# A change to a kernel

A Trainium2 kernel in Tile. Each change is traced through the code before it is run; then its result is given, and at the end why.

## The inputs

From the reference program:

~~~python
D_MODEL = 1024
BATCH = 1
SEQ = 256
DEPTH = 2
RWKV_HEADS = 8
RWKV_HEAD_DIM = 64
RWKV_WIDTH = RWKV_HEADS * RWKV_HEAD_DIM
DECAY_LORA = 64
AAA_LORA = 64
GATE_LORA = 128
RWKV_GN_EPS = 64e-5
RWKV_COLS = 3 * RWKV_WIDTH + DECAY_LORA + AAA_LORA + GATE_LORA
CONF_WIDTH = 256
CONF_CONV_WIDTH = 31
CONF_COLS = 2 * CONF_WIDTH
SHORT_WIDTH = 256
SHORT_CONV_WIDTH = 3
SHORT_COLS = 3 * SHORT_WIDTH
N_BRANCHES = 3
GATE_COLS = N_BRANCHES * D_MODEL
IN_COLS = RWKV_COLS + CONF_COLS + SHORT_COLS + GATE_COLS
D_FF = 2816
N_EXPERTS = 8
TOP_K = 2
EXPERT_FF = 2816
MOE_BLOCK = 256
LN_EPS = 1e-5
kernel_name = "hybrid_rwkv7_conformer_shortconv_moe_deepnorm"
~~~

The reference program's inputs, by name, type and shape:

~~~text
x: float32 [1, 256, 1024]
w_in: float32 [2, 1024, 6144]
rwkv_mu: float32 [2, 1792]
rwkv_w0: float32 [2, 512]
rwkv_w2: float32 [2, 64, 512]
rwkv_a0: float32 [2, 512]
rwkv_a2: float32 [2, 64, 512]
rwkv_g2: float32 [2, 128, 512]
rwkv_k_k: float32 [2, 512]
rwkv_k_a: float32 [2, 512]
rwkv_r_k: float32 [2, 8, 64]
rwkv_ln_g: float32 [2, 512]
rwkv_ln_b: float32 [2, 512]
rwkv_w_o: float32 [2, 512, 1024]
conf_dw: float32 [2, 31, 256]
conf_dw_b: float32 [2, 256]
conf_ln_g: float32 [2, 256]
conf_ln_b: float32 [2, 256]
conf_w_o: float32 [2, 256, 1024]
short_dw: float32 [2, 3, 256]
short_w_o: float32 [2, 256, 1024]
w_out: float32 [2, 1024, 1024]
ln1_g: float32 [2, 1024]
ln1_b: float32 [2, 1024]
ffn_w_gate: float32 [1, 1024, 2816]
ffn_w_up: float32 [1, 1024, 2816]
ffn_w_down: float32 [1, 2816, 1024]
moe_router: float32 [1, 1024, 8]
moe_w_gate: float32 [1, 8, 1024, 2816]
moe_w_up: float32 [1, 8, 1024, 2816]
moe_w_down: float32 [1, 8, 2816, 1024]
ln2_g: float32 [2, 1024]
ln2_b: float32 [2, 1024]
~~~

## The kernel

This version passes the check below. Parts that the changes do not touch are left out, as marked.

~~~python
import math
from contextlib import ExitStack
import numpy as np
import concourse.bass as bass
import concourse.bacc as bacc
import concourse.tile as tile
from concourse import mybir
from concourse.bass_utils import run_bass_kernel_spmd
F32 = mybir.dt.float32
F32R = mybir.dt.float32r
U32 = mybir.dt.uint32
I32 = mybir.dt.int32
AF = mybir.ActivationFunctionType
OP = mybir.AluOpType
AX = mybir.AxisListType
PSUM = bass.MemoryType.PSUM
D = 1024
T = 256
DEPTH = 2
NH = 8
CH = 4
FF = 2816
NE = 8
NJ = FF // 256
ALPHA = (2.0 * DEPTH) ** 0.25
LN_EPS = 1e-5
GN_EPS = 64e-5
EDEC = math.exp(-0.5)
R0, K0, V0, WA, PG, CF, SH, GT0 = 0, 4, 8, 12, 13, 14, 18, 24
PROJ_A = [(WA, PG), (K0, K0 + 1), (K0 + 2, K0 + 3), (R0, R0 + 1), (R0 + 2, R0 + 3),
          (V0, V0 + 1), (V0 + 2, V0 + 3)]
PROJ_B = [(CF, CF + 2), (CF + 1, CF + 3)]
PROJ_C = [(SH + 2, SH + 4), (SH + 3, SH + 5), (SH, SH + 1)]
PROJ_G = [(GT0 + 8 + n, GT0 + 16 + n) for n in range(8)]
PROJ_GA = [(GT0 + 2 * n, GT0 + 2 * n + 1) for n in range(4)]
RING, HL = 3, 3
CUT = (360,)
R2 = (2, 6), (3, 6)
STEPS = 1, 1, 1, 15
BIG = 4
LIMITS = 128, 64
LAG = 2
SPLITS = 3, 4, 3, 2, 3
PAR = {}
# ... lines 45 to 49 left out
NPAR = _n
# ... lines 51 to 54 left out
    def proj(w, pairs):
        for a, b in pairs:
            u = np.stack([w[:, c * 128:(c + 1) * 128].reshape(8, 128, 128) for c in (a, b)])
            units.append(u.transpose(2, 0, 1, 3).reshape(128, 2048))
    def outs(w, kt):
        n = 16 // kt
        u = w.reshape(kt, 128, 8 // n, n, 128).transpose(2, 1, 3, 0, 4)
        for g in range(8 // n):
            units.append(u[g].reshape(128, 2048))
    def rows(w):
        k = w.shape[0] // 256
        u = w.reshape(k, 2, 128, 1024).transpose(0, 2, 1, 3)
        for g in range(k):
            units.append(u[g].reshape(128, 2048))
# ... lines 69 to 99 left out
    def cm(a):
        return a.reshape(-1, 128).T
# ... lines 102 to 119 left out
class Net:
    A_TAGS = ("a", "Pi", "QR", "XV", "r", "k", "kk", "v", "RH")
    def __init__(self, ctx, tc, A, out, dbg=None, stop=None):
# ... lines 123 to 126 left out
        self.cst = ctx.enter_context(tc.tile_pool(name="cst", bufs=1))
        self.act = ctx.enter_context(tc.tile_pool(name="act", bufs=1))
        self.ring = ctx.enter_context(tc.tile_pool(name="ring", bufs=RING))
        self.hl = ctx.enter_context(tc.tile_pool(name="hl", bufs=HL))
        self.psA = ctx.enter_context(tc.tile_pool(name="psA", bufs=3, space=PSUM))
        self.psB = ctx.enter_context(tc.tile_pool(name="psB", bufs=5, space=PSUM))
# ... lines 133 to 137 left out
    def dump(self, name, ap):
        if name in self.dbg:
            self.nc.sync.dma_start(self.dbg[name], ap)
    def pa(self):
        return self.psA.tile([128, 512], F32, name="pa")
    def pb(self):
        return self.psB.tile([128, 512], F32, name="pb")
    def fetch(self, src=None):
# ... lines 146 to 149 left out
        raw = pool.tile([128, 2048], F32, name=name)
# ... lines 151 to 159 left out
    def pick(self, pools, i):
        i %= sum(n for _, n in pools)
        for p, n in pools:
            if i < n:
                return p
            i -= n
    def split(self, src):
        pool = self.pick(self.hls, self.nhl)
        self.nhl += 1
        with ExitStack() as es:
            for n, ins in self.gates:
                if self.nhl > n:
                    es.enter_context(self.tc.issue_after(ins.ins))
            hi = pool.tile([128, 1024], F32R, name="hi")
            self.nc.scalar.copy(hi, src)
            lo = pool.tile([128, 1024], F32R, name="lo")
            self.nc.vector.tensor_sub(lo, src, hi)
        return hi, lo
    def halves(self):
        raw = self.fetch()
        for h in range(2):
            yield self.split(raw[:, h * 1024:(h + 1) * 1024])
    def mm3(self, out, lh, ll, rh, rl, start, stop):
        mm = self.nc.tensor.matmul
        mm(out, lhsT=lh, rhs=rh, start=start, stop=False)
        mm(out, lhsT=lh, rhs=rl, start=False, stop=False)
        mm(out, lhsT=ll, rhs=rh, start=False, stop=stop)
    def after(self, n, ins):
        self.gates.append((self.nhl + n, ins))
    def hold(self, m, dve, act, n):
        if m:
            self.after(n, dve)
            self.after(n, act[1])
    def stt(self, out, a, s, b, op0=OP.mult, op1=OP.add):
        return self.nc.vector.scalar_tensor_tensor(out, a, s, b, op0=op0, op1=op1)
    def hilo(self, pool, src, shape, name, bufs=None):
        hi = pool.tile(shape, F32R, name=name + "h", bufs=bufs)
        lo = pool.tile(shape, F32R, name=name + "l", bufs=bufs)
        self.nc.scalar.copy(hi, src)
        self.nc.vector.tensor_sub(lo, src, hi)
        return hi, lo
    def constants(self):
        with self.tc.tile_pool(name="tmpc", bufs=1, side="right") as tp:
            self.constants_(tp)
    def constants_(self, tp):
        nc, cst, A = self.nc, self.cst, self.A
        jp = tp.tile([128, 128], I32, name="jp")
        nc.gpsimd.iota(jp, pattern=[[1, 128]], base=0, channel_multiplier=-1)
        self.ident = cst.tile([128, 128], F32, name="ident")
        nc.vector.tensor_scalar(self.ident, jp, 0.0, None, op0=OP.is_equal)
        self.upper = cst.tile([128, 128], F32, name="upper")
        nc.vector.tensor_scalar(self.upper, jp, 0.0, None, op0=OP.is_ge)
        ti = tp.tile([128, 128], I32, name="ti")
        nc.gpsimd.iota(ti, pattern=[[0, 2], [1, 64]], base=0, channel_multiplier=0)
        si = tp.tile([128, 1], I32, name="si")
        nc.gpsimd.iota(si, pattern=[[0, 1]], base=0, channel_multiplier=1)
        tf = tp.tile([128, 128], F32, name="tf")
        nc.vector.tensor_copy(tf, ti)
        pf = tp.tile([128, 1], F32, name="pf")
        nc.vector.tensor_copy(pf, si)
        half = tp.tile([128, 1], F32, name="half")
        nc.vector.tensor_scalar(half, pf, 64.0, None, op0=OP.is_ge)
        sf = tp.tile([128, 1], F32, name="sf")
        self.stt(sf, half, -64.0, pf)
        mask = self.mc.tile([128, 128], F32, name="mask")
# ... lines 225 to 227 left out
        sb = tp.tile([128, 1], F32, name="sb")
        ci = tp.tile([128, 1], I32, name="ci")
# ... lines 230 to 232 left out
        tb = tp.tile([128, 64], F32, name="tb")
        tbi = tp.tile([128, 64], I32, name="tbi")
        nc.gpsimd.iota(tbi, pattern=[[1, 4], [0, 16]], base=0, channel_multiplier=0)
        nc.vector.tensor_copy(tb, tbi)
        m1 = self.mc.tile([128, 64], F32, name="m1")
        m2 = self.mc.tile([128, 64], F32, name="m2")
        s2 = tp.tile([128, 1], F32, name="s2")
        t2 = tp.tile([128, 64], F32, name="t2")
# ... lines 241 to 246 left out
        self.od = self.mc.tile([128, 1], F32, name="od")
        nc.vector.tensor_single_scalar(ci, si, 1, op=OP.bitwise_and)
        nc.vector.tensor_copy(self.od, ci)
        self.ev = self.mc.tile([128, 1], F32, name="ev")
        nc.vector.tensor_scalar(self.ev, self.od, -1.0, 1.0, op0=OP.mult, op1=OP.add)
        self.nev = self.mc.tile([128, 1], F32, name="nev")
        nc.vector.tensor_scalar(self.nev, self.ev, -1.0, None, op0=OP.mult)
        eyei = tp.tile([128, 256], I32, name="eyei")
        nc.gpsimd.iota(eyei, pattern=[[1, 16], [-1, 16]], base=0, channel_multiplier=0)
        self.eye = self.mc.tile([128, 16, 16], F32, name="eye")
        nc.vector.tensor_scalar(self.eye.rearrange("p a b -> p (a b)"), eyei, 0.0, None, op0=OP.is_equal)
        self.bd = self.mc.tile([128, 128], F32, name="bd")
# ... lines 259 to 261 left out
        self.bdm = self.mc.tile([128, 128], F32, name="bdm")
        nc.vector.tensor_scalar(self.bdm, self.bd, 1.0 / 64.0, None, op0=OP.mult)
        self.hs = self.mc.tile([128, 4, 8], F32, name="hs")
# ... lines 265 to 268 left out
        self.hsm = self.mc.tile([128, 4, 8], F32, name="hsm")
        nc.vector.tensor_scalar(self.hsm, self.hs, 1.0 / 64.0, None, op0=OP.mult)
        pt = self.pb()
        self.hsT = self.mc.tile([8, 4, 128], F32, name="hsT")
# ... lines 273 to 275 left out
        self.onc = self.mc.tile([128, 128], F32, name="onc")
        nc.vector.memset(self.onc, 1.0 / 256.0)
        self.rst = self.mc.tile([128, 256], F32, name="rst")
        nc.vector.memset(self.rst, 1.0)
        nc.vector.memset(self.rst.rearrange("p (c t) -> p c t", t=64)[:, :, 0:1], 0.0)
        self.Sbd = [self.mc.tile([128, 4, 2, 64], F32, name=f"Sbd{i}") for i in range(2)]
        for t in self.Sbd:
            nc.vector.memset(t, 0.0)
        self.eps = cst.tile([128, 2], F32, name="eps")
        nc.vector.memset(self.eps[:, 0:1], LN_EPS)
        nc.vector.memset(self.eps[:, 1:2], GN_EPS)
    def params(self):
        nc = self.nc
        self.par = self.mc.tile([128, DEPTH, NPAR], F32, name="par")
        nc.gpsimd.dma_start(self.par, self.A["par"])
        self.omu = self.mc.tile([128, DEPTH, 18], F32, name="omu")
        nc.vector.tensor_scalar(self.omu[:, :, 0:14], self.par[:, :, 0:14], -1.0, 1.0, op0=OP.mult, op1=OP.add)
        ka = PAR["k_a"][0]
        nc.vector.tensor_scalar(self.omu[:, :, 14:18], self.par[:, :, ka:ka + 4], -1.0, 1.0, op0=OP.mult, op1=OP.add)
    def p(self, l, name, i):
        c = PAR[name][0] + i
        return self.par[:, l, c:c + 1]
    def start(self):
        nc, A = self.nc, self.A
        raw = self.ring.tile([128, 2048], F32, name="raw")
        w = A["wst"][0]
        self.unit = 1
        with self.tc.tile_pool(name="xin", bufs=1) as xp:
            xf = xp.tile([128, 8, T], F32, name="xf")
# ... lines 305 to 309 left out
            self.xTh = self.act.tile([128, 8, T], F32R, name="xTh")
            self.xTl = self.act.tile([128, 8, T], F32R, name="xTl")
# ... lines 312 to 316 left out
    def proj(self, region, hl):
        hi, lo = hl
        for k in range(8):
            s = slice(k * 128, (k + 1) * 128)
            self.mm3(region, hi[:, s], lo[:, s], self.xTh[:, k], self.xTl[:, k], k == 0, k == 7)
    def proj2(self):
        ps = self.pa()
        first, self.first = self.first, None
        for c, hl in enumerate(first or self.halves()):
            self.proj(ps[:, c * 256:(c + 1) * 256], hl)
        return ps
    def proj2_steps(self):
        ps = self.pa()
        for c, hl in enumerate(self.halves()):
            self.proj(ps[:, c * 256:(c + 1) * 256], hl)
            yield
        return ps
    def mixer(self, l):
        nc, tc = self.nc, self.tc
        other = self.fill(l)
        def step(n=1):
            for _ in range(n):
                next(other, None)
        W, WA_ = self.rwb, self.rw
        def t4(name, dt=F32, bufs=None):
            return (WA_ if name in self.A_TAGS else W).tile([128, 4, T], dt, name=name, bufs=bufs)
        dst = {"r": t4("r"), "k": t4("k"), "v": t4("v")}
        wa = W.tile([128, T], F32, name="Ls")
        pg = W.tile([128, T], F32, name="Tm")
        def shifted(ps, ct):
            t = W.tile([128, T], F32, name="sh", bufs=2)
            nc.gpsimd.memset(t[:, 0:1], 0.0)
            nc.scalar.activation(t[:, 1:T], ps[:, 0:T - 1], AF.Copy, scale=self.p(l, "mu", ct))
            o = wa if ct == WA else pg if ct == PG else dst["rkv"[ct // 4]][:, ct % 4, :]
            self.stt(o, ps, self.omu[:, l, ct:ct + 1], t)
        a = t4("a")
        P = W.tile([128, 16, 65], F32, name="P")
# ... lines 354 to 388 left out
        for pair in PROJ_A:
            ps = self.proj2()
            if pair[0] == WA:
                lora = self.ring.tile([128, 2048], F32, name="raw")[:, 0:1024]
# ... lines 393 to 405 left out
        kk = t4("kk")
# ... lines 407 to 410 left out
        ps = self.pb()
        for i in range(4):
            nc.tensor.matmul(ps[0:8, 0:T], lhsT=self.hs[:, i], rhs=sq[:, i], start=i == 0, stop=i == 3)
        d2 = W.tile([8, T], F32, name="d2")
        nc.vector.tensor_scalar(d2, ps[0:8, 0:T], 1e-24, None, op0=OP.max)
        nc.vector.reciprocal(d2, d2)
        QR = WA_.tile([128, 4, CH, 2, 64], F32, name="QR")
        BK = [W.tile([128, 4, 2, 64], F32, name="BK", bufs=5) for _ in range(CH)]
        c4 = "p a (c t) -> p a c t"
        Pv = P.rearrange("p (a c) t -> p a c t", c=CH)
        for i in range(4):
            t = W.tile([128, T], F32, name="sh", bufs=2)
# ... lines 423 to 442 left out
        PC = W.tile([128, 4, CH], F32, name="PC")
# ... lines 444 to 447 left out
        XV = WA_.tile([128, CH, NH, 64], F32, name="XV")
# ... lines 449 to 465 left out
        M = W.tile([128, 2, 2, NH, 128], F32, name="M")
# ... lines 467 to 476 left out
        for c in range(CH):
# ... lines 478 to 480 left out
            BKt.append(W.tile([128, NH, 64], F32, name="BK", bufs=5))
# ... lines 482 to 484 left out
        y = WA_.tile([128, 16, 32], F32, name="kk")
# ... lines 486 to 490 left out
        Ls = W.tile([128, 16, 16], F32, name="Ls")
        self.stt(Ls, y[:, :, 0:16], self.nev, y[:, :, 16:32], OP.mult, OP.subtract)
        Tm = W.tile([128, 16, 16], F32, name="Tm")
        nc.vector.tensor_copy(Tm, self.eye)
        tmp = W.tile([128, 256], F32, name="tmpT")
# ... lines 496 to 500 left out
        TT = WA_.tile([128, 16, 64], F32, name="r")
        TN = WA_.tile([128, 16, 64], F32, name="k")
        nc.gpsimd.memset(TT, 0.0)
        nc.gpsimd.memset(TN, 0.0)
        for dstT, view in ((TT, "p t s -> p t s"), (TN, "p t s -> p s t")):
            E = WA_.tile([128, 16, 2, 16], F32, name="RH")
# ... lines 507 to 514 left out
        LT = []
        for n, m in (("a", self.m1), ("Pi", self.m2)):
            Lt = WA_.tile([128, 16, 64], F32, name=n)
# ... lines 518 to 522 left out
        def behind(n):
            with tc.issue_after(last[-1].ins):
                step(n)
        def sysmm(lhsT, rhs):
            out = []
            for b in range(2):
                ps = self.pb()
                for s in (slice(0, 64), slice(64, 128)):
                    for n in range(8):
                        ins = nc.tensor.matmul(ps[s, n * 64:(n + 1) * 64], lhsT=lhsT[s, 8 * b + n],
                                               rhs=rhs[s, 8 * b + n], start=True, stop=True)
                out.append(ps.rearrange("p (n t) -> p n t", n=8))
            last.append(ins)
            return out
        U = W.tile([128, 16, 64], F32, name="tmp", bufs=2)
        for b, ps in enumerate(sysmm(LT[0], TN)):
# ... lines 539 to 548 left out
        U = W.tile([128, 16, 64], F32, name="tmp", bufs=2)
        for b, ps in enumerate(sysmm(LT[1], TN)):
# ... lines 551 to 558 left out
        O = t4("P")
        S = None
        for c in range(CH):
# ... lines 562 to 573 left out
            RH = WA_.tile([128, NH, 64], F32, name="RH")
# ... lines 575 to 610 left out
            S = Sn
# ... lines 612 to 622 left out
        ps = self.pb()
        for i in range(4):
            nc.tensor.matmul(ps[0:8, 0:T], lhsT=self.hsm[:, i], rhs=sq[:, i], start=i == 0, stop=i == 3)
        rs = W.tile([8, T], F32, name="d2")
# ... lines 627 to 646 left out
    def x_old(self, l):
        self.xo = []
        for m, n in enumerate(("r", "k")):
            t = self.rw.tile([128, D], F32, name=n)
            self.nc.gpsimd.dma_start(t, (self.A["xtok"] if l == 0 else self.xsave)[m])
            self.xo.append(t)
    def fill(self, l):
        nc, tc = self.nc, self.tc
        self.ybc = self.act.tile([128, 8, T], F32, name="ybc")
        yc = self.act.tile([128, 8, T], F32, name="ga")
        with tc.tile_pool(name="fl", bufs=1) as W:
            u = W.tile([128, 2, T + 30], F32, name="u")
            nc.gpsimd.memset(u[:, :, 0:30], 0.0)
            for i, pair in enumerate(PROJ_B):
                ps = yield from self.proj2_steps()
                sg = W.tile([128, T], F32, name="sg", bufs=2)
                nc.scalar.activation(sg, ps[:, T:2 * T], AF.Sigmoid)
                nc.vector.tensor_mul(u[:, i, 30:], ps[:, 0:T], sg)
            z = W.tile([128, 2, T + 2], F32, name="z")
            nc.gpsimd.memset(z[:, :, 0:2], 0.0)
            sy = W.tile([128, 2, T], F32, name="sy")
            for i, pair in enumerate(PROJ_C):
                ps = yield from self.proj2_steps()
                if i < 2:
                    sg = W.tile([128, T], F32, name="sg", bufs=2)
# ... lines 672 to 683 left out
            cv = W.tile([128, 2, T], F32, name="cv")
# ... lines 685 to 693 left out
            sq = W.tile([128, 2, T], F32, name="sy")
# ... lines 695 to 700 left out
            rs = W.tile([128, T], F32, name="sg", bufs=2)
# ... lines 702 to 724 left out
        self.ga = self.act.tile([128, 8, T], F32, name="ga")
# ... lines 726 to 728 left out
    def merge(self, l):
        nc = self.nc
        mh = self.rw.tile([128, 8, T], F32R, name="QR")
        ml = self.rw.tile([128, 8, T], F32R, name="XV")
        for g in range(2):
            raw = self.fetch()
            for hn in range(2):
# ... lines 736 to 744 left out
                t = self.rw.tile([128, 2, T], F32, name="RH")
# ... lines 746 to 749 left out
        self.acc = [self.pb() for _ in range(4)]
# ... lines 751 to 758 left out
    def out_mm(self, lh, ll, hl, m, k, last, ns=(0, 1)):
        for n in ns:
            s = slice(n * 512, (n + 1) * 512)
            self.mm3(self.acc[2 * m + n], lh, ll, hl[0][:, s], hl[1][:, s], k == 0, k == last)
    def ln_rows(self, idx, pool, names=("lnG", "lnB")):
        G = pool.tile([128, D], F32, name=names[0])
        B = pool.tile([128, D], F32, name=names[1])
        self.row_load(G, idx, 0)
        self.row_load(B, idx, 1)
        return G, B
    def row_load(self, t, idx, j):
        row = self.A["lnp"][idx, j]
        self.nc.gpsimd.dma_start(t, bass.AP(tensor=row.tensor, offset=row.offset, ap=[[0, 128], [1, D]]))
    def norm(self, m, src, G, B, out=None):
# ... lines 773 to 775 left out
        st = cst.tile([128, 2, 6], F32, name="st", bufs=2)
# ... lines 777 to 781 left out
        mv = cst.tile([128, 2], F32, name="mv", bufs=2)
        nc.vector.bn_aggr(mv, st)
        rs = cst.tile([128, 1], F32, name="rs", bufs=2)
# ... lines 785 to 793 left out
    def to_T(self, m, dst=None):
        nc = self.nc
        if dst is None:
            if m == 0:
                self.xTh = self.act.tile([128, 8, T], F32R, name="xTh")
                self.xTl = self.act.tile([128, 8, T], F32R, name="xTl")
            c = slice(m * 128, (m + 1) * 128)
            dst = self.xTh[:, :, c], self.xTl[:, :, c]
        ins = []
# ... lines 803 to 815 left out
    def ffn(self, l, W):
        nc = self.nc
        self.acc = None
        def down(m, j, hh, hl2, wd, ns=(0, 1)):
            for f in range(2):
                s = slice(m * 128, (m + 1) * 128)
                self.out_mm(hh[:, f, s], hl2[:, f, s], wd[f], m, 2 * j + f, 2 * NJ - 1, ns)
        todo = []
        for j in range(NJ):
            hh = W.tile([128, 2, T], F32R, name="hh", bufs=3)
            hl2 = W.tile([128, 2, T], F32R, name="hl2", bufs=3)
            for f in range(2):
                ps = self.proj2()
                sg = W.tile([128, T], F32, name="fs", bufs=2)
# ... lines 830 to 845 left out
    def route_consts(self):
        nc, C = self.nc, self.cst
        self.rt = C.tile([128, 8, NE], F32, name="rt")
        nc.gpsimd.dma_start(self.rt, self.A["router"])
        it = C.tile([128, 128], I32, name="it")
        nc.gpsimd.iota(it, pattern=[[1, 128]], base=0, channel_multiplier=0)
        self.io8 = C.tile([128, NE], F32, name="io8")
        nc.vector.tensor_copy(self.io8, it[:, 0:NE])
        self.slot = C.tile([128, 128], F32, name="slot")
        nc.vector.tensor_scalar(self.slot, it, 1.0, None, op0=OP.add)
        self.ones = C.tile([128, 128], F32, name="ones")
        nc.vector.memset(self.ones, 1.0)
        self.identr = C.tile([128, 128], F32R, name="identr")
        nc.vector.tensor_copy(self.identr, self.ident)
        self.slot2 = C.tile([128, 128], F32, name="slot2")
        nc.vector.tensor_copy(self.slot2[:, 0:64], self.slot[:, 0:64])
        nc.vector.tensor_copy(self.slot2[:, 64:128], self.slot[:, 0:64])
        self.fold = C.tile([128, 64], F32, name="fold")
        nc.vector.tensor_add(self.fold, self.ident[:, 0:64], self.ident[:, 64:128])
        self.tie = C.tile([128, NE], F32, name="tie")
        nc.vector.tensor_scalar(self.tie, self.io8, -1.0, float(NE - 1), op0=OP.mult, op1=OP.add)
        nc.vector.memset(self.tie[:, 0:1], 8192.0)
        self.posr = C.tile([128, 2, NE], F32, name="posr")
        self.wtr = C.tile([128, 2, NE], F32, name="wtr")
        self.sel = C.tile([128, 2, NE], F32, name="sel")
        self.pos = C.tile([128, 2, NE], F32, name="pos")
        self.wt = C.tile([128, 2, NE], F32, name="wt")
        self.top = C.tile([128, 2, 8], F32, name="top")
        self.oh8 = C.tile([128, 2, 2, NE], F32, name="oh8")
        self.lg = C.tile([128, 2, NE], F32, name="lg")
        self.xkh = self.xkl = None
    def route_mm(self, m, xT):
        ps = self.psr = self.pa()
        for k in range(8):
            ins = self.nc.tensor.matmul(ps[:, 0:NE], lhsT=xT[:, k], rhs=self.rt[:, k], start=k == 0, stop=k == 7)
        return ins
    def route(self, m):
        nc, C, ps = self.nc, self.cst, self.psr
        nc.vector.tensor_copy(self.lg[:, m], ps[:, 0:NE])
        nc.vector.max(self.top[:, m], self.lg[:, m])
        idx = C.tile([128, 8], U32, name="idx", bufs=2)
        nc.vector.max_index(idx, self.top[:, m], self.lg[:, m])
        xf = C.tile([128, 2], F32, name="idxf", bufs=2)
        nc.vector.tensor_copy(xf, idx[:, 0:2])
        for j in range(2):
            nc.vector.tensor_scalar(self.oh8[:, m, j], self.io8, xf[:, j:j + 1], None, op0=OP.is_equal)
        nc.vector.tensor_add(self.sel[:, m], self.oh8[:, m, 0], self.oh8[:, m, 1])
    def places(self):
        nc = self.nc
        for m in range(2):
            ps = self.pa()
            if m:
                nc.tensor.matmul(ps[:, 0:NE], lhsT=self.ones, rhs=self.sel[:, 0], start=True, stop=False)
            nc.tensor.matmul(ps[:, 0:NE], lhsT=self.upper, rhs=self.sel[:, m], start=m == 0, stop=True)
            nc.vector.tensor_mul(self.pos[:, m], ps[:, 0:NE], self.sel[:, m])
    def weights(self, W):
        nc, C = self.nc, self.cst
        ps = self.pb()
        for m in range(2):
            nc.tensor.matmul(ps[:, 0:NE], lhsT=self.ones, rhs=self.sel[:, m], start=m == 0, stop=m == 1)
        cnt = C.tile([128, NE], F32, name="cnt")
        nc.vector.tensor_copy(cnt, ps[:, 0:NE])
        self.rank(cnt, W)
        ex = C.tile([128, 2, 2], F32, name="ex")
# ... lines 910 to 912 left out
        den = C.tile([128, 2], F32, name="den")
# ... lines 914 to 922 left out
    def rank(self, cnt, W):
        nc, C = self.nc, self.cst
        tmp = W.tile([128, 256], F32, name="fs", bufs=2)
        key = C.tile([128, NE], F32, name="key")
# ... lines 927 to 930 left out
        rk = C.tile([128, NE], F32, name="rk")
        nc.vector.tensor_reduce(rk, sq, axis=AX.X, op=OP.add)
        self.perm = C.tile([128, NE, NE], F32, name="perm")
# ... lines 934 to 936 left out
        of = C.tile([128, NE], F32, name="of")
        nc.vector.tensor_reduce(of, sq, axis=AX.X, op=OP.add)
        self.order = C.tile([128, NE], I32, name="order")
        nc.vector.tensor_copy(self.order, of)
        self.permute(self.posr, self.pos, W)
        self.cap = C.tile([128, NE], F32, name="cap")
        nc.vector.tensor_scalar(self.cap, rk, float(BIG), float(LIMITS[0] - LIMITS[1]), op0=OP.is_lt, op1=OP.mult)
        nc.vector.tensor_scalar(self.cap, self.cap, float(LIMITS[1]), None, op0=OP.add)
        over = C.tile([128, NE], F32, name="over")
        nc.vector.tensor_sub(over, cnt, self.cap)
        most = C.tile([128, 1], F32, name="most")
        nc.vector.tensor_reduce(most, over, axis=AX.X, op=OP.max)
        nc.vector.tensor_scalar(most, most, 0.0, None, op0=OP.max)
        self.most = C.tile([128, 1], I32, name="mosti")
        nc.vector.tensor_copy(self.most, most)
    def permute(self, out, src, W):
        nc = self.nc
        t = W.tile([128, 256], F32, name="fs", bufs=2)[:, 0:128].rearrange("p (m a b) -> p m a b", m=2, a=NE)
        for m in range(2):
            nc.vector.tensor_mul(t[:, m], self.perm, src[:, m, None, :].to_broadcast([128, NE, NE]))
        nc.vector.tensor_reduce(out, t, axis=AX.X, op=OP.add)
    def one_hots(self, big, small, W):
        nc = self.nc
        oh = W.tile([128, 2, 256], F32R, name="ohm", bufs=2)
        ins = []
        for m in range(2):
            if big is not None:
                pos = self.posr if big else self.pos
                ins.append(nc.vector.tensor_scalar(oh[:, m, 0:128], self.slot, pos[:, m, big:big + 1], None,
                                                   op0=OP.is_equal))
            if small is not None:
                ins.append(nc.vector.tensor_scalar(oh[:, m, 128:256], self.slot2, self.posr[:, m, small:small + 1],
                                                   None, op0=OP.is_equal))
        return oh, ins
    def gather(self, oh, big, small, W):
        nc = self.nc
        a, b = (0 if big else 128), (192 if small else 128)
        w = b - a
        if big:
            xh = W.tile([128, 8, 128], F32R, name="xeh", bufs=2)
            xl = W.tile([128, 8, 128], F32R, name="xel", bufs=2)
        if small:
            xs = W.tile([128, 8, 128], F32R, name="xes", bufs=2)
        def mms(kp, pool):
            ps = pool()
            for kk in range(2):
                s = slice((2 * kp + kk) * 128, (2 * kp + kk + 1) * 128)
                o = ps[:, kk * w:(kk + 1) * w]
                for m in range(2):
                    nc.tensor.matmul(o, lhsT=self.xkh[:, m, s], rhs=oh[:, m, a:b], start=m == 0, stop=False)
                    nc.tensor.matmul(o, lhsT=self.xkl[:, m, s], rhs=oh[:, m, a:b], start=False, stop=m == 1)
            return ps[:, 0:2 * w].rearrange("p (k c) -> p k c", k=2)
        def parts(pv, kp):
            q = slice(2 * kp, 2 * kp + 2)
            if big:
                yield xh[:, q], xl[:, q], pv[:, :, 0:128]
            if small:
                yield xs[:, q, 0:64], xs[:, q, 64:128], pv[:, :, w - 64:w]
        def highs(pv, kp):
            for hi, _, src in parts(pv, kp):
                nc.scalar.copy(hi, src)
        def lows(pv, kp):
            return [nc.vector.tensor_sub(lo, src, hi) for hi, lo, src in parts(pv, kp)]
        return ((xh, xl) if big else None), (xs if small else None), mms, highs, lows
    def expert_unit(self, r, j, c):
        if r == 0:
            return self.A["wst"][self.base + 3 * j + c]
        if not self.who:
            for i in range(1, NE):
                self.who[i] = self.nc.values_load(self.order[0:1, i:i + 1], engines=(mybir.EngineType.SP,),
                                                  min_val=0, max_val=NE - 1)
        src = self.A["wst"][bass.ds(self.who[r] * (3 * NJ) + (self.base + 3 * j + c), 1)]
        return src.rearrange("a p c -> p (a c)")
    def moe(self, W):
        nc, tc = self.nc, self.tc
        acc = self.macc
        u, n = self.unit, sum(n for _, n in self.rings)
        order = [(self.pick(self.rings, u + i), "raw") for i in range(n)] + [(self.act, "ga")]
        self.cycle = [order[(i - u) % (n + 1)] for i in range(n + 1)]
        self.base, self.who = u, {}
        E = mybir.EngineType
        streams = [[(r, j) for r in range(BIG) for j in range(NJ)],
                   [(r, j) for r in range(BIG, NE) for j in range(NJ)]]
        steps = [streams[0].pop(0) for _ in range(2)]
        while streams[0] or streams[1]:
            for st in (streams[1], streams[0]):
                if st:
                    steps.append(st.pop(0))
        halves = []
        for i in range(len(steps) + LAG):
            if i < len(steps):
                halves += [(0, steps[i], h) for h in range(4)]
            if i >= LAG:
                halves += [(1, steps[i - LAG], f) for f in range(2)]
        later, now, seq = [], 0, 0
        def at(lag, fn):
            nonlocal seq
            seq += 1
            later.append((now + lag, seq, fn))
        def due(t):
            while True:
                ready = sorted(x for x in later if x[0] <= t)
                if not ready:
                    return
                later.remove(ready[0])
                ready[0][2]()
        xe, oht, Y, hid, gps, ohs = {}, {}, {}, {}, {}, {}
        def turn(r, lag):
            oh, c = ohs[r]
            def mm():
                ps = self.psB.tile([128, 512], F32R, name="pb")
                for m in range(2):
                    nc.tensor.transpose(ps[:, m * 128:(m + 1) * 128], oh[:, m, c:c + 128], self.identr)
                def cp():
                    oht[r] = W.tile([128, T], F32R, name="oht", bufs=4)
                    nc.scalar.copy(oht[r], ps[:, 0:T])
                at(4, cp)
            at(lag, mm)
        def coming(big, small, lag, gap):
            def go():
                oh, _ = self.one_hots(big, small, W)
                xb, xs, mms, highs, lows = self.gather(oh, big is not None, small is not None, W)
                if big is not None:
                    xe[big], ohs[big] = xb, (oh, 0)
                if small is not None:
                    xe[small], ohs[small] = xs, (oh, 128)
                for kp in range(4):
                    def pe(kp=kp):
                        pv = mms(kp, self.pb)
                        at(4, lambda: highs(pv, kp))
                        at(4, lambda: lows(pv, kp))
                    at(1 + gap * kp, pe)
                for i, r in enumerate((big, small)):
                    if r is not None:
                        turn(r, 4 * gap + 2 + 2 * i)
            at(lag, go)
        def hidden_big(r, j, ps):
            sg = W.tile([128, 256], F32, name="fs", bufs=2)
            nc.scalar.activation(sg, ps[:, 0:256], AF.Silu)
            nc.vector.tensor_mul(sg, sg, ps[:, 256:512])
            def turned():
                pt = self.pa()
                for f in range(2):
                    nc.tensor.transpose(pt[:, f * 128:(f + 1) * 128], sg[:, f * 128:(f + 1) * 128], self.ident)
                pv = pt[:, 0:256].rearrange("p (a t) -> p a t", a=2)
                def split():
                    hh = W.tile([128, 2, 128], F32R, name="hh", bufs=2)
                    hl = W.tile([128, 2, 128], F32R, name="hl2", bufs=2)
                    nc.scalar.copy(hh, pv)
                    nc.vector.tensor_sub(hl, pv, hh)
                    hid[r, j] = hh, hl
                at(3, split)
            at(1, turned)
        def hidden_small(r, j, ps):
            gu = W.tile([128, 512], F32, name="gu")
# ... lines 1092 to 1097 left out
            def act():
                sg = W.tile([128, 2, 64], F32, name="fs", bufs=2)
                nc.scalar.activation(sg, pv[:, 0:2], AF.Silu)
                nc.vector.tensor_mul(sg, sg, pv[:, 2:4])
                def split():
                    hh = W.tile([128, 2, 128], F32R, name="hh", bufs=2)
                    nc.scalar.copy(hh[:, :, 0:64], sg)
                    nc.vector.tensor_sub(hh[:, :, 64:128], sg, hh[:, :, 0:64])
                    hid[r, j] = (hh,)
                at(2, split)
            at(3, act)
        def scatter(r, quick=False):
            y = Y.pop(r)
            d = 0 if quick else 1
            def half(n):
                s = slice(n * 512, (n + 1) * 512)
                yh = W.tile([128, 512], F32R, name="yh", bufs=2)
                yl = W.tile([128, 512], F32R, name="yl", bufs=2)
                nc.scalar.copy(yh, y[n])
                nc.vector.tensor_sub(yl, y[n], yh)
                def mm(m):
                    ps = self.pb()
                    nc.tensor.matmul(ps, lhsT=oht[r][:, m * 128:(m + 1) * 128], rhs=yh, start=True, stop=False)
                    nc.tensor.matmul(ps, lhsT=oht[r][:, m * 128:(m + 1) * 128], rhs=yl, start=False, stop=True)
                    at(d, lambda: self.stt(acc[:, m, s], ps, self.wtr[:, m, r:r + 1], acc[:, m, s]))
                for m in range(2):
                    at(d * (1 + 2 * m), lambda m=m: mm(m))
            at(4 * d, lambda: half(0))
            at(6 * d, lambda: half(1))
        def product(kind, rj, i, hl):
            r, j = rj
            big = r < BIG
            hi, lo = hl
            if kind == 0:
                if i == 0:
                    gps[rj] = self.pa()
                ps = gps[rj]
                for kk in range(2):
                    k, s = 2 * i + kk, slice(kk * 512, (kk + 1) * 512)
                    if big:
                        self.mm3(ps, xe[r][0][:, k], xe[r][1][:, k], hi[:, s], lo[:, s], k == 0, k == 7)
                    else:
                        self.mm2(ps, xe[r][:, k], hi[:, s], lo[:, s], k == 0, k == 7)
                if i == 3:
                    del gps[rj]
                    at(4, lambda: (hidden_big if big else hidden_small)(r, j, ps))
            else:
                while rj not in hid:
                    x = min(later)
                    later.remove(x)
                    x[2]()
                if r not in Y:
                    Y[r] = [self.pb(), self.pb()]
                for n in range(2):
                    s = slice(n * 512, (n + 1) * 512)
                    first, last = j == 0 and i == 0, j == NJ - 1 and i == 1
                    h = hid[rj]
                    if big:
                        self.mm3(Y[r][n], h[0][:, i], h[1][:, i], hi[:, s], lo[:, s], first, last)
                    else:
                        self.mm2(Y[r][n], h[0][:, i], hi[:, s], lo[:, s], first, last)
                if i == 1:
                    del hid[rj]
                    if j == NJ - 1:
                        scatter(r, quick=now > len(halves) - 8)
        oh, ins = self.one_hots(0, None, W)
        xe[0], _, mms, highs, lows = self.gather(oh, True, False, W)
        ohs[0] = oh, 0
        for kp in range(4):
            pv = mms(kp, self.pa)
            highs(pv, kp)
            ins += lows(pv, kp)
        self.after(SPLITS[1], ins[SPLITS[4]])
        with tc.manual_schedule(engines={E.PE, E.DVE, E.Activation, E.SP}):
            raw = None
            for now, (kind, rj, i) in enumerate(halves):
                if i % 2 == 0:
                    raw = self.fetch(self.expert_unit(*rj, 2 if kind else i // 2))
                h = i % 2
                hl = self.split(raw[:, h * 1024:(h + 1) * 1024])
                product(kind, rj, i, hl)
                if now == 0:
                    at(1, lambda: self.weights(W))
                    for m in range(2):
                        at(3, lambda m=m: nc.scalar.mul(acc[:, m], self.xt[m], ALPHA))
                    coming(None, BIG, 2, 1)
                    turn(0, 12)
                r, j = rj
                if kind == 0 and i == 0 and j == 2 and 0 < r + 1 < BIG:
                    coming(r + 1, r + 1 + BIG, 1, 6)
                due(now)
            due(1 << 30)
    def mm2(self, out, l, rh, rl, start, stop):
        self.nc.tensor.matmul(out, lhsT=l, rhs=rh, start=start, stop=False)
        self.nc.tensor.matmul(out, lhsT=l, rhs=rl, start=False, stop=stop)
    def spill(self, W, base, after):
        nc, tc, K = self.nc, self.tc, self.cst
        most = nc.values_load(self.most[0:1, 0:1], min_val=0, max_val=T)
        wst = self.A["wst"]
        pos = K.tile([128, 2, NE], F32, name="spos")
        wt = K.tile([128, 2, NE], F32, name="swt")
        tmp = K.tile([128, 2, NE - 1], F32, name="rot")
        oh = W.tile([128, 2, 128], F32R, name="ohm", bufs=2)
        both = self.ring.tile([128, 2048], F32, name="raw")
        xe = both[:, 0:1024].rearrange("p (k t) -> p k t", k=8)
        ya = both[:, 1024:2048]
        oht = W.tile([128, T], F32, name="oht", bufs=4)
        raw = [W.tile([128, 512], F32, name=n, bufs=2) for n in ("yh", "yl", "yh", "yl")]
        sg = W.tile([128, 256], F32, name="fs", bufs=2)
        h = W.tile([128, 2, 128], F32, name="hh", bufs=2)
        ps, pt = self.pa(), self.pb()
        pr = self.psA.tile([128, 512], F32R, name="pa")
# ... lines 1210 to 1251 left out
    def run(self):
        nc, tc = self.nc, self.tc
        self.mixc = ExitStack()
        self.mc = self.mixc.enter_context(tc.tile_pool(name="mixc", bufs=1))
        self.start()
        dram = self.ctx.enter_context(tc.tile_pool(name="dram", bufs=1, space=bass.MemoryType.DRAM))
        self.xsave = dram.tile([2, 128, D], F32, name="xsave")
        for l in range(DEPTH):
            moe = l % 2
            rw = ExitStack()
            self.rw = W = rw.enter_context(tc.tile_pool(name=f"rw{l}", bufs=1, side="right", reuse_waits="tile"))
            with tc.tile_pool(name=f"rwb{l}", bufs=1, reuse_waits="tile") as self.rwb:
# ... lines 1264 to 1267 left out
            with tc.tile_pool(name=f"ring{l}", bufs=RING2, reuse_waits="tile") as R, \
                    tc.tile_pool(name=f"hl{l}", bufs=HL2, reuse_waits="tile") as H:
# ... lines 1270 to 1274 left out
                G, B = self.ln_rows(2 * l, W, ("kk", "v"))
                x = self.act.tile([128, 2, D], F32, name="ga")
                self.xt = [x[:, m] for m in range(2)]
                if moe:
                    self.macc = self.act.tile([128, 2, D], F32, name="ybc")
                    kh, kl = [self.act.tile([128, 2, D], F32R, name=n) for n in ("xTh", "xTl")]
                xT = []
                for m in range(2):
                    ins = self.norm(m, [self.acc[2 * m], self.acc[2 * m + 1]], G, B)
                    if moe:
                        xT.append(W.tile([128, 8, 128], F32, name=("a", "r")[m]))
# ... lines 1286 to 1307 left out
                with tc.tile_pool(name=f"ffn{l}", bufs=1, side="right", reuse_waits="tile") as W:
                    if not moe:
                        G, B = self.ln_rows(2 * l + 1, W)
# ... lines 1311 to 1316 left out
                    else:
# ... lines 1318 to 1320 left out
                        gb = self.ring.tile([128, 2, D], F32, name="raw")
# ... lines 1322 to 1324 left out
                        fin = self.ring.tile([128, 2, D], F32, name="raw")
                        def close():
                            for m in range(2):
                                self.norm(m, None, gb[:, 0], gb[:, 1], fin[:, m])
                                for n, q in enumerate((nc.sync, nc.scalar)):
                                    s = slice(n * 512, (n + 1) * 512)
                                    q.dma_start(self.out[m][:, s], fin[:, m, s])
# ... lines 1332 to 1336 left out
def kernel(**inputs):
# ... lines 1338 to 1340 left out
    for k, v in arrays.items():
        feed[f"in_{k}"] = v
        A[k] = nc.dram_tensor(f"in_{k}", v.shape, mybir.dt.from_np(v.dtype), kind="ExternalInput").ap()
    out = nc.dram_tensor("out_0_dram", (2, 128, D), F32, kind="ExternalOutput").ap()
# ... lines 1345 to 1350 left out
~~~

## The check

Each version is built for the chip and then run in the instruction-level simulator with its race detector on. The run must end, and the outputs must be finite and agree with the reference within bounds. A version can fail by a data race, a semaphore race, a deadlock, NaN or inf, wrong values, a read of memory that it has not written, or a refusal by the build. The simulator fills memory that was never written with NaN and refuses most reads of bytes that still belong to an earlier tile. Tile gives a tile its slot at its first write; tiles of one tag take their slots in the order in which the code first writes them, while other ready work may be reordered; a deadlock over slots is found when the kernel is built. The race detector takes semaphore waits and drains, with what follows from them, as order. Queue order serves between TensorE's matmuls and transposes, except in the row-tile case below; on another engine it does not order a compute instruction's write after an earlier compute instruction's read, whatever the distance. It also counts as data races, when nothing orders them, two engines on one PSUM bank and 32-partition quadrant, reads included; two matmuls from different row tiles of one tiling mode into one bank and quadrant; and two Pool instructions in which different Q7 cores both read or both write the same 16 partitions, the cores being counted from each operand's start partition. A wait on an engine's compute instruction covers its earlier compute instructions. Most reads of SBUF or PSUM bytes last written under another tensor's name are refused, padding included.

## Change 1, to the kernel above

~~~diff
--- before.py
+++ after.py
@@ -972,32 +972,22 @@
         nc = self.nc
         a, b = (0 if big else 128), (192 if small else 128)
         w = b - a
-        if big:
-            xh = W.tile([128, 8, 128], F32R, name="xeh", bufs=2)
-            xl = W.tile([128, 8, 128], F32R, name="xel", bufs=2)
-        if small:
-            xs = W.tile([128, 8, 128], F32R, name="xes", bufs=2)
-        def mms(kp, pool):
+        xb = W.tile([128, 2, 8, 128], F32R, name="xeb", bufs=2) if big else None
+        xs = W.tile([128, 8, 128], F32R, name="xes", bufs=2) if small else None
+        def mms(k, pool):
             ps = pool()
-            for kk in range(2):
-                s = slice((2 * kp + kk) * 128, (2 * kp + kk + 1) * 128)
-                o = ps[:, kk * w:(kk + 1) * w]
+            s = slice(k * 128, (k + 1) * 128)
+            for p, x in enumerate((self.xkh, self.xkl)):
                 for m in range(2):
-                    nc.tensor.matmul(o, lhsT=self.xkh[:, m, s], rhs=oh[:, m, a:b], start=m == 0, stop=False)
-                    nc.tensor.matmul(o, lhsT=self.xkl[:, m, s], rhs=oh[:, m, a:b], start=False, stop=m == 1)
-            return ps[:, 0:2 * w].rearrange("p (k c) -> p k c", k=2)
-        def parts(pv, kp):
-            q = slice(2 * kp, 2 * kp + 2)
+                    nc.tensor.matmul(ps[:, p * w:(p + 1) * w], lhsT=x[:, m, s], rhs=oh[:, m, a:b],
+                                     start=m == 0, stop=m == 1)
+            return ps[:, 0:2 * w].rearrange("p (h c) -> p h c", h=2)
+        def copies(pv, k):
+            if small:
+                nc.scalar.copy(xs[:, k].rearrange("p (h c) -> p h c", h=2), pv[:, :, w - 64:w])
             if big:
-                yield xh[:, q], xl[:, q], pv[:, :, 0:128]
-            if small:
-                yield xs[:, q, 0:64], xs[:, q, 64:128], pv[:, :, w - 64:w]
-        def highs(pv, kp):
-            for hi, _, src in parts(pv, kp):
-                nc.scalar.copy(hi, src)
-        def lows(pv, kp):
-            return [nc.vector.tensor_sub(lo, src, hi) for hi, lo, src in parts(pv, kp)]
-        return ((xh, xl) if big else None), (xs if small else None), mms, highs, lows
+                return nc.scalar.copy(xb[:, :, k], pv[:, :, 0:128])
+        return xb, xs, mms, copies
     def expert_unit(self, r, j, c):
         if r == 0:
             return self.A["wst"][self.base + 3 * j + c]
@@ -1032,6 +1022,8 @@
         def at(lag, fn):
             nonlocal seq
             seq += 1
+            left = len(halves) - now
+            lag = min(lag, 1 if left < 10 else 2 if left < 18 else lag)
             later.append((now + lag, seq, fn))
         def due(t):
             while True:
@@ -1055,20 +1047,19 @@
         def coming(big, small, lag, gap):
             def go():
                 oh, _ = self.one_hots(big, small, W)
-                xb, xs, mms, highs, lows = self.gather(oh, big is not None, small is not None, W)
+                xb, xs, mms, copies = self.gather(oh, big is not None, small is not None, W)
                 if big is not None:
                     xe[big], ohs[big] = xb, (oh, 0)
                 if small is not None:
                     xe[small], ohs[small] = xs, (oh, 128)
-                for kp in range(4):
-                    def pe(kp=kp):
-                        pv = mms(kp, self.pb)
-                        at(4, lambda: highs(pv, kp))
-                        at(4, lambda: lows(pv, kp))
-                    at(1 + gap * kp, pe)
+                for k in range(8):
+                    def pe(k=k):
+                        pv = mms(k, self.pb)
+                        at(min(gap, 3), lambda: copies(pv, k))
+                    at(1 + gap * k, pe)
                 for i, r in enumerate((big, small)):
                     if r is not None:
-                        turn(r, 4 * gap + 2 + 2 * i)
+                        turn(r, 8 * gap + 4 + 4 * i)
             at(lag, go)
         def hidden_big(r, j, ps):
             sg = W.tile([128, 256], F32, name="fs", bufs=2)
@@ -1119,9 +1110,9 @@
                     ps = self.pb()
                     nc.tensor.matmul(ps, lhsT=oht[r][:, m * 128:(m + 1) * 128], rhs=yh, start=True, stop=False)
                     nc.tensor.matmul(ps, lhsT=oht[r][:, m * 128:(m + 1) * 128], rhs=yl, start=False, stop=True)
-                    at(d, lambda: self.stt(acc[:, m, s], ps, self.wtr[:, m, r:r + 1], acc[:, m, s]))
+                    at(3 * d, lambda: self.stt(acc[:, m, s], ps, self.wtr[:, m, r:r + 1], acc[:, m, s]))
                 for m in range(2):
-                    at(d * (1 + 2 * m), lambda m=m: mm(m))
+                    at(d * (1 + 4 * m + 6 * n), lambda m=m: mm(m))
             at(4 * d, lambda: half(0))
             at(6 * d, lambda: half(1))
         def product(kind, rj, i, hl):
@@ -1135,7 +1126,7 @@
                 for kk in range(2):
                     k, s = 2 * i + kk, slice(kk * 512, (kk + 1) * 512)
                     if big:
-                        self.mm3(ps, xe[r][0][:, k], xe[r][1][:, k], hi[:, s], lo[:, s], k == 0, k == 7)
+                        self.mm3(ps, xe[r][:, 0, k], xe[r][:, 1, k], hi[:, s], lo[:, s], k == 0, k == 7)
                     else:
                         self.mm2(ps, xe[r][:, k], hi[:, s], lo[:, s], k == 0, k == 7)
                 if i == 3:
@@ -1160,14 +1151,13 @@
                     del hid[rj]
                     if j == NJ - 1:
                         scatter(r, quick=now > len(halves) - 8)
-        oh, ins = self.one_hots(0, None, W)
-        xe[0], _, mms, highs, lows = self.gather(oh, True, False, W)
+        oh, _ = self.one_hots(0, None, W)
+        xe[0], _, mms, copies = self.gather(oh, True, False, W)
         ohs[0] = oh, 0
-        for kp in range(4):
-            pv = mms(kp, self.pa)
-            highs(pv, kp)
-            ins += lows(pv, kp)
-        self.after(SPLITS[1], ins[SPLITS[4]])
+        for k in range(8):
+            ins = copies(mms(k, self.pa), k)
+            if k == 5:
+                self.after(SPLITS[1], ins)
         with tc.manual_schedule(engines={E.PE, E.DVE, E.Activation, E.SP}):
             raw = None
             for now, (kind, rj, i) in enumerate(halves):
@@ -1181,10 +1171,10 @@
                     for m in range(2):
                         at(3, lambda m=m: nc.scalar.mul(acc[:, m], self.xt[m], ALPHA))
                     coming(None, BIG, 2, 1)
-                    turn(0, 12)
+                    turn(0, 18)
                 r, j = rj
-                if kind == 0 and i == 0 and j == 2 and 0 < r + 1 < BIG:
-                    coming(r + 1, r + 1 + BIG, 1, 6)
+                if kind == 0 and i == 0 and j == 3 and 0 < r + 1 < BIG:
+                    coming(r + 1, r + 1 + BIG, 1, 4)
                 due(now)
             due(1 << 30)
     def mm2(self, out, l, rh, rl, start, stop):
~~~

### Trace

1. The diff, in order.
 - `gather`: the tags "xeh" and "xel" become one tile `xb` [128,2,8,128], tag "xeb", bufs=2. `xs` keeps tag "xes". `mms` takes one k and puts the xkh product in columns 0:w and the xkl product in w:2w of one bank. `copies` replaces `highs`/`lows`; all copies are on ACT.
 - `at`: the lag is capped near the end of the run.
 - `coming`: eight single-k steps, copies `min(gap, 3)` later, turns at `8 * gap + 4 + 4 * i`.
 - `scatter`: stt lag 3*d, mm lag `d * (1 + 4 * m + 6 * n)`. Touches tag "pb".
 - `product`: reads `xe[r][:, 0, k]` and `xe[r][:, 1, k]`.
 - First gather: eight pa tiles; the gate is the k == 5 copy on ACT.
 - Loop: `turn(0, 18)`, and `coming(r + 1, r + 1 + BIG, 1, 4)` at j == 3.

2. Does the new arithmetic still give hi and lo? `oh` is one-hot, so `xkh^T @ oh` picks out high parts and `xkl^T @ oh` low parts. Both sources are already F32R tiles, so the F32R copy keeps them. The sum hi + lo is the gathered row, as it was when the subtraction formed lo. Values hold.

3. Do the two accumulation groups in one bank disturb each other? The loop runs p outside, m inside: group p=0 does start, then stop; only then does p=1 start. The Trainium skill's PSUM page says that a first matmul clears the written bits of the bank, not the data. Group 0 needs no further adding, so its data stay. With both sides w=192, 2w=384 of 512 columns; big alone gives 256, small alone 128. This closes.

4. Shapes and legality. `xb[:, :, k]` is [128,2,128] and `pv[:, :, 0:128]` is the same. `xs[:, k]` splits into [128,2,64], matched by `pv[:, :, w - 64:w]`: columns 128:192 with both, 0:64 for small alone. High parts land in 0:64 and low parts in 64:128, as `mm2` expects. ACT reads PSUM and writes SBUF, which the PSUM page allows. Bytes: xeb 2*8*128*4 = 8192 per buffer, equal to xeh plus xel, so no growth.

5. The first gather. Eight pa tiles pass through three slots, each read by one ACT copy traced right after its matmuls. `copies` with big returns the copy, so `ins` at k=5 is an ACT instruction, and `issue_after(ins.ins)` draws edges from later ACT split copies to an earlier traced instruction. No edge points forward, so no cycle arises.

6. Slots of "pb" (five) while both streams hold Y (four). In steady state let t be the down half ending big r. Scatter mms for big fall at t+5, t+9, t+13, t+17, each read 3 later. Y[r+1] is first written at t+11: other stream 2, new 2, one transient from t+9, five in all. The small scatter starts at t+12: half 0 at t+16, mms at t+17, t+21, t+25, t+29. At t+17: big Y 2, small y[1] 1, two transients, five. Its last stt is at t+32. The up half of j=3 is t+31, so `go` runs at t+32 and the first gather matmul at t+33, read at t+36, next at t+37. Turns fall at go+36 and go+40; the second's first write is traced just before the first's `cp` in the same `due`, and that `cp` depends only on earlier transposes. No slot cycle is seen.

7. The end cap. The last big down at j=10 has four halves after it, so `quick` gives d=0 and the order is by seq: both halves, then the mms. Nested closures still register only after their producers have run. This closes.

8. First small gather: does each `xs[:, k]` get written before the product that reads it? Facts: `coming(None, BIG, 2, 1)` is called at now=0, so `go` runs in `due(2)` with now=2. `at(1 + gap * k, pe)` with gap=1 puts pe(k) at 3+k. `at(min(gap, 3), lambda: copies(pv, k))` puts the copy at 4+k: k=0 at 4, k=5 at 9, k=6 at 10, k=7 at 11.
 Readers: `steps` starts with (0,0) and (0,1), then `for st in (streams[1], streams[0])` appends (4,0). With LAG=2, halves 0–3 are (0,0), 4–7 are (0,1), 8–11 are (4,0), 12–13 the first down. So half 8 reads k=0,1 (copied at 4 and 5), half 9 reads k=2,3 (6, 7), half 10 reads k=4,5 (8, 9), half 11 reads k=6,7 (10, 11).

9. At now=11 the loop body calls `product(kind, rj, i, hl)` first and `due(now)` last. The k=7 copy is queued for time 11, so it is traced in `due(11)`, after `self.mm2(ps, xe[r][:, k], ...)` with k=7. Can anything run it early? The loop `while rj not in hid` drains `later`, but only for kind 1, first met at now=12. The new cap needs fewer than 18 halves left; 88 steps give 528. Neither applies.
 Against the former constants: kp=3 ran at 2+1+3 = 6 and its reads at 10, before half 11, so the earlier schedule just fitted. Eight steps instead of four, with a copy one later, miss by one turn.

10. What does the read meet? `xe[4]` was set in `go`, and the tile has its slot from the k=0 copy at time 4, so Python raises no missing key. Columns of k=7 in this tile have no earlier writer: it is the first "xes" tile, and only the k=0 to 6 copies precede. Tile can order the matmul only after traced writes, so the later copy is placed as a write after the read. PE therefore reads 512 bytes per partition that were never written under this name, either NaN fill or an earlier tile's bytes.

11. Later gathers: gap 4 puts the k=7 copy at go+32, turn small at go+40, with the next r's first up half seven big steps after j=4, far beyond. The first turns, both at 18, have `cp` at 22 with Y[0] live: four pb at most. Those close.

12. Weighing. Slots, shapes, values and accumulation close. The k=7 read of the first small gather precedes its only write in traced order, on every schedule, so the forecast is a read of unwritten memory; NaN in the output would be its consequence, met later.

Verdict before the run: it reads memory that it has not written, or goes out of bounds (chance of passing: 4 in 100).

### Result

The version read memory that it had not written, or went out of bounds.

~~~text
RuntimeError: Attempt to read data for sbuf tensor xes_7906 (id: 841) accessed memory that's potentially conflicting with
  - Pi_7128 (line 342, 
~~~

## Trying a fix

Steps 8 to 10 found this: xes_7906 (id 841) is the first "xes" tile, and its unwritten k=7 bytes still belong to Pi_7128 (line 342); the message is cut there. A repair can trace that copy by `due(10)`; starting the gather one half earlier does so.

~~~diff
--- before.py
+++ after.py
@@ -1171,5 +1171,5 @@
                     for m in range(2):
                         at(3, lambda m=m: nc.scalar.mul(acc[:, m], self.xt[m], ALPHA))
-                    coming(None, BIG, 2, 1)
+                    coming(None, BIG, 1, 1)
                     turn(0, 18)
                 r, j = rj
~~~

`go` then runs in `due(1)`, after `weights`, whose sequence number is lower, so `posr` is ready. The copies fall at 3 to 10, and half 11 finds k=6 and k=7 written. The small turn moves to 17, next to `turn(0, 18)`: with Y[0], four "pb" tiles. The new risk is PE waiting earlier for `posr`, whose producers are all traced before. The hidden risk is later: scatter and gather at gap 4 can contend for the five "pb" slots. Chance of passing: 84 in 100.

The patched version passed the check.

The run confirms that tracing every copy by turn 10 closes the refused read, and that the "pb" contention named in the forecast does not fail the check; the patched version was not run on a chip. The patch cures the fault: each `xs` column now has its write before its read. It gives up one turn between `weights` and the first gather matmul, and keeps the whole change. No other printed call needs the same repair.

## Why change 1 failed

Tile can order a read only after writes already traced; a write traced later is placed behind the read. The check's own description then decides the result: most reads of bytes that still belong to an earlier tile are refused, and this matmul's is one. Before the change, the last copies of this gather ran at turn 10, one turn before half 11, and that alone protected the read. A chip would be harmed too: by the code, PE multiplies by leftover bytes and the copy comes later.

The trace in hindsight. Steps 8 to 10 decided it, and their numbers recount. The result settles step 10's choice: the bytes belonged to an earlier tile.

Step 6 is false in "The small scatter starts at t+12". Big 10 is at position 19 and small 10 at position 22, so it starts at t+18. Half 0 is then t+22, the matmuls t+23, t+27, t+31 and t+35, and the last stt t+38, against "t+32". "At t+17: big Y 2, small y[1] 1, two transients" should be both Y pairs and one transient. So at t+33 the gather asks for a sixth "pb" tile beside four Y and the transient of t+31.

The patched version leaves those lags as they were and passed, so the request for a sixth tile is only a wait. The stt at t+34, which frees a tile, needs nothing that PE does after the waiting matmul.

To carry over. When a staged gather is cut into more, later steps, compare the turn of its last copy with the half that first reads that index, counting whether the consumer is traced before or after the deferred work of the same turn.
